# A change to a kernel

A Trainium2 kernel in Tile. Each change is traced through the code before it is run; then its result is given, and at the end why.

## The inputs

From the reference program:

~~~python
D_MODEL = 1024
BATCH = 1
SEQ = 1024
DEPTH = 2
GRID_W = 64
Q_BLOCK = 128
EPS = 1e-6
MIN_FORGET = 1e-20
A_HEADS = 6
A_KV_HEADS = 2
A_GROUP = A_HEADS // A_KV_HEADS
A_HEAD_DIM = 64
A_AXIS_DIM = A_HEAD_DIM // 2
ROPE_THETA = 10000.0
A_WIDTH = A_HEADS * A_HEAD_DIM
A_KV_WIDTH = A_KV_HEADS * A_HEAD_DIM
B_HEADS = 4
B_HEAD_DIM = 48
B_V_DIM = 2 * B_HEAD_DIM
B_QK_WIDTH = B_HEADS * 2 * B_HEAD_DIM
B_WIDTH = B_HEADS * B_V_DIM
C_HEADS = 4
C_KEY_DIM = 64
C_VAL_DIM = 64
C_KEY_WIDTH = C_HEADS * C_KEY_DIM
C_VAL_WIDTH = C_HEADS * C_VAL_DIM
C_CHUNK = 16
D_MIX = A_WIDTH + B_WIDTH + C_VAL_WIDTH
IN_SPLITS = (A_WIDTH, A_KV_WIDTH, A_KV_WIDTH,
             B_QK_WIDTH, B_QK_WIDTH, B_WIDTH,
             C_KEY_WIDTH, C_KEY_WIDTH, C_KEY_WIDTH, C_VAL_WIDTH, C_VAL_WIDTH)
IN_COLS = A_WIDTH + 2 * A_KV_WIDTH + 2 * B_QK_WIDTH + B_WIDTH + 3 * C_KEY_WIDTH + 2 * C_VAL_WIDTH
D_FF = 2816
CONV_W = 3
kernel_name = 'hymba_style_bidir_hybrid_trunk'
def setup_inputs(seed: int = 0) -> dict:
    key = jax.random.key(seed)
    ks = jax.random.split(key, 17)
    f32 = jnp.float32
    def nrm(k, shape, scale):
        return jax.random.normal(k, shape, f32) * scale
    def gain(k, shape):
        return 1.0 + 0.02 * jax.random.normal(k, shape, f32)
    return {
        'x': nrm(ks[0], (BATCH, SEQ, D_MODEL), 1.0),
        'attn_norm': gain(ks[1], (DEPTH, D_MODEL)),
        'w_in': nrm(ks[2], (DEPTH, D_MODEL, IN_COLS), D_MODEL ** -0.5),
        'a_q_norm': gain(ks[3], (DEPTH, A_HEAD_DIM)),
        'a_k_norm': gain(ks[4], (DEPTH, A_HEAD_DIM)),
        'b_q_norm': gain(ks[5], (DEPTH, B_HEAD_DIM)),
        'b_k_norm': gain(ks[6], (DEPTH, B_HEAD_DIM)),
        'b_lambda': nrm(ks[7], (DEPTH, 4, B_HEAD_DIM), 0.1),
        'b_sub_norm': gain(ks[8], (DEPTH, B_WIDTH)),
        'c_lb_logits': nrm(ks[9], (DEPTH, C_KEY_WIDTH), 0.5),
        'c_out_norm': gain(ks[10], (DEPTH, C_VAL_WIDTH)),
        'w_out': nrm(ks[11], (DEPTH, D_MIX, D_MODEL), D_MIX ** -0.5),
        'ffn_norm': gain(ks[12], (DEPTH, D_MODEL)),
        'w_up': nrm(ks[13], (DEPTH, D_MODEL, 2 * D_FF), D_MODEL ** -0.5),
        'conv_w': nrm(ks[14], (DEPTH, CONV_W, D_FF), CONV_W ** -0.5),
        'conv_b': nrm(ks[15], (DEPTH, D_FF), 0.02),
        'w_down': nrm(ks[16], (DEPTH, D_FF, D_MODEL), D_FF ** -0.5),
    }
def setup_inputs(seed=0):
    import zlib
    import numpy as np
    out = dict(_drawn_inputs(seed))
    spreads = {}
    factors = {'a_q_norm': 8.0,
     'a_k_norm': 8.0,
     'b_q_norm': 4.756,
     'b_k_norm': 4.95,
     'b_lambda': 2.768,
     'b_sub_norm': 4.349,
     'c_lb_logits': 3.367,
     'c_out_norm': 6.844,
     'ffn_norm': 2.848,
     'conv_b': 3.957}
    for name, (base, spread) in spreads.items():
        noise = np.random.default_rng([zlib.crc32(name.encode()), seed]).standard_normal(out[name].shape)
        drawn = base * np.exp(spread * noise) if base else spread * noise
        out[name] = __import__('jax').numpy.asarray(drawn.astype(out[name].dtype))
    for name, factor in factors.items():
        out[name] = (out[name] * factor).astype(out[name].dtype)
    return out
~~~

## The kernel

This version passes the check below. Parts that the changes do not touch are left out, as marked.

~~~python
import math
from contextlib import ExitStack
import concourse.bass as bass
import concourse.tile as tile
from concourse import mybir
from concourse._compat import with_exitstack
F32 = mybir.dt.float32
F32R = mybir.dt.float32r
F16 = mybir.dt.float16
U8 = mybir.dt.uint8
AF = mybir.ActivationFunctionType
ALU = mybir.AluOpType
AX = mybir.AxisListType.X
P = 128
D = 1024
T = 1024
KC = D // P
NT = T // P
DEPTH = 2
EPS = 1e-6
MIN_FORGET = 1e-20
D_FF = 2816
NFF = D_FF // P
NGRP = NFF // 2
LEVELS = (1, 2, 4, 8, 16, 32, 64)
A_H, A_KV, A_D = 6, 2, 64
B_H, B_D, B_V = 4, 48, 96
CIN = 256
PP_GA, PP_GF, PP_LB, PP_SUB = 0, 16, 32, 36
PP_CW, PP_CB, PP_N = 44, 44 + 2 * NFF * 3, 44 + 2 * NFF * 4
BR_GQ, BR_GK, BR_BQ, BR_BK, BR_CG, BR_LAM, BR_N = 0, 64, 128, 176, 224, 480, 672
NSLOT = 47
def run_ahead(main, side, ratio):
    due = 0.0
    for _ in main:
        due += ratio
        while due >= 1.0 and side is not None:
            due -= 1.0
            if next(side, False) is False:
                side = None
    if side is not None:
        for _ in side:
            pass
class Trunk:
    def __init__(self, ctx, tc, ins, out):
        self.tc, self.nc, self.i, self.out = tc, tc.nc, ins, out
        nc = tc.nc
        self.cp = ctx.enter_context(tc.tile_pool(name="const", bufs=1))
        self.u = ctx.enter_context(tc.tile_pool(name="u", bufs=NSLOT))
        self.sm = ctx.enter_context(tc.tile_pool(name="sm", bufs=4))
        self.lp = ctx.enter_context(tc.tile_pool(name="lp", bufs=1))
        self.dr = ctx.enter_context(tc.tile_pool(name="dr", bufs=1, space=bass.MemoryType.DRAM))
        self.ps2 = ctx.enter_context(tc.tile_pool(name="ps2", bufs=3, space=bass.MemoryType.PSUM))
        self.ps1 = ctx.enter_context(tc.tile_pool(name="ps1", bufs=2, space=bass.MemoryType.PSUM))
        self.n = 0
        def const(name, shape, dt=F32):
            t = self.cp.tile(shape, dt, name=name, tag=name)
            return t
        self.ident = const("ident", [P, P])
        nc.sync.dma_start(self.ident, ins["c_ident"])
        self.pp = const("pp", [P, PP_N])
        nc.sync.dma_start(self.pp, ins["p_pp"])
        self.identr = const("identr", [P, P], F32R)
        nc.vector.tensor_copy(self.identr, self.ident)
        self.ones = const("ones", [P, P])
        nc.vector.memset(self.ones, 1.0)
        self.mhalf = const("mhalf", [P, 64])
        nc.vector.memset(self.mhalf, -0.5)
        self.toep = const("toep", [P, 1920], F16)
        self.mask = const("mask", [P, 2, len(LEVELS), 64], U8)
        self.late_consts = False
        self.lbp = const("lbp", [P, DEPTH, 4])
    def slot(self, shape, dt=F32, name="u"):
        self.n += 1
        return self.u.tile(shape, dt, name=f"{name}_{self.n}", tag="u")
    def small(self, shape, dt=F32, name="s", bufs=None):
        self.n += 1
        return self.sm.tile(shape, dt, name=f"{name}_{self.n}", tag=name, bufs=bufs)
    def bank2(self, shape, dt=F32):
        self.n += 1
        return self.ps2.tile(shape, dt, name=f"pa_{self.n}", tag="pa")
    def bank1(self, shape, dt=F32):
        self.n += 1
        return self.ps1.tile(shape, dt, name=f"pb_{self.n}", tag="pb")
    def load_late_consts(self):
        nc = self.nc
        m = self.slot([P, 896], name="mtmp")
        nc.sync.dma_start(m, self.i["c_mask"])
        nc.gpsimd.tensor_copy(self.mask.rearrange("p d l t -> p (d l t)"), m)
        for j in range(2):
            w = self.slot([P, 960], name="ttmp")
            nc.sync.dma_start(w, self.i["c_toep"][j])
            nc.gpsimd.tensor_copy(self.toep[:, 960 * j : 960 * j + 960], w)
    def rsqrt(self, out, ss, n, shape):
        nc = self.nc
        nc.vector.tensor_scalar(out, ss, 1.0 / n, EPS, op0=ALU.mult, op1=ALU.add)
        w = 1
        for s in shape:
            w *= s
        e = self.mhalf[:, :w]
        nc.gpsimd.tensor_tensor(out, out, e, op=ALU.pow)
    def lower_bounds(self):
        nc = self.nc
        lg = self.pp[:, PP_LB : PP_LB + 4].rearrange("p (l q) -> p l q", l=2)
        mx = self.small([P, 2], name="lb_m", bufs=1)
        e = self.small([P, 2, 2], name="lb_e", bufs=1)
        s = self.small([P, 2], name="lb_s", bufs=1)
        nc.vector.tensor_tensor(mx, lg[:, 0, :], lg[:, 1, :], op=ALU.max)
        for l in range(2):
# ... lines 110 to 113 left out
        for l in range(2):
            nc.vector.tensor_tensor(e[:, l, :], e[:, l, :], s, op=ALU.mult)
        acc = self.small([P, 2], name="lb_a", bufs=1)
        nc.vector.tensor_copy(acc, e[:, 0, :])
        for l in range(2):
            if l:
                nc.vector.tensor_tensor(acc, acc, e[:, l, :], op=ALU.add)
            nc.vector.tensor_tensor(self.lbp[:, l, 0:2], acc, e[:, 0, :], op=ALU.subtract)
            nc.vector.tensor_scalar(self.lbp[:, l, 0:2], self.lbp[:, l, 0:2], 0.0, None, op0=ALU.max)
            nc.vector.tensor_scalar(self.lbp[:, l, 2:4], self.lbp[:, l, 0:2], -1.0, 1.0, op0=ALU.mult, op1=ALU.add)
    def norm(self, X, goff):
        nc = self.nc
        xh, xl = [], []
        acc = self.slot([P, T], name="ssq")
        for c in range(KC):
            g = self.pp[:, goff + c : goff + c + 1]
            h = self.slot([P, T], F32R, name="xh")
            lo = self.slot([P, T], F32R, name="xl")
            nc.scalar.activation(h, X[c], AF.Copy, scale=g)
            nc.vector.scalar_tensor_tensor(lo, X[c], g, h, op0=ALU.mult, op1=ALU.subtract)
            if c == 0:
# ... lines 135 to 141 left out
        ps = self.bank1([P, NT])
# ... lines 143 to 146 left out
        pb = self.bank2([P, T])
# ... lines 148 to 153 left out
        return xh, xl, r, rbc
    def piece(self, src, shape, hi_eng="act"):
        nc = self.nc
        w = self.slot(shape, name="wraw")
        nc.sync.dma_start(w, src)
        h = self.slot(shape, F32R, name="wh")
        lo = self.slot(shape, F32R, name="wl")
        if hi_eng == "act":
            nc.scalar.activation(h, w, AF.Copy)
        else:
            nc.vector.tensor_copy(h, w)
        nc.vector.tensor_tensor(lo, w, h, op=ALU.subtract)
        return h, lo
    def mm_feature_major(self, ps, wh, wl, xh, xl, ks):
        nc = self.nc
        n = len(ks)
        for j, k in enumerate(ks):
            for w, x, first, last in ((wh(k), xh[k], j == 0, False), (wh(k), xl[k], False, False), (wl(k), xh[k], False, j == n - 1)):
                for hf in range(2):
                    nc.tensor.matmul(ps[:, hf * 512 : hf * 512 + 512], w, x[:, hf * 512 : hf * 512 + 512], start=first, stop=last)
    def mm_token_major(self, ps, t, W, xh, xl, cols):
        nc = self.nc
        ts = slice(t * P, (t + 1) * P)
        for k in range(KC):
            wh, wl = W[k // 2]
            for x, w, first, last in ((xh[k], wh, k == 0, False), (xh[k], wl, False, False), (xl[k], wh, False, k == KC - 1)):
                nc.tensor.matmul(ps, x[:, ts], w[:, k % 2, :cols], start=first, stop=last)
    def weight_plan(self):
        i, plan = self.i, []
        for l in range(DEPTH):
            def group(name, cols):
                for j in range(4):
                    plan.append((i[name][l, j], [P, 2, cols]))
            def blocks(name, js):
                for j in js:
                    plan.append((i[name][l, j], [P, KC, P]))
# ... lines 190 to 205 left out
        self.raws = []
    def prefetch(self, n, raw=1):
        nc = self.nc
        want = min(len(self.plan), self.given + n + raw)
        while len(self.raws) < want:
            src, shape = self.plan[len(self.raws)]
            w = self.slot(shape, name="wraw")
            nc.sync.dma_start(w, src)
            self.raws.append(w)
            split = min(len(self.plan), self.given + n)
            while len(self.ready) < min(split, len(self.raws)):
                self.split_next()
        while len(self.ready) < min(len(self.plan), self.given + n):
            self.split_next()
    def split_next(self):
        nc = self.nc
        j = len(self.ready)
        w, shape = self.raws[j], self.plan[j][1]
        h = self.slot(shape, F32R, name="wh")
        lo = self.slot(shape, F32R, name="wl")
        nc.scalar.activation(h, w, AF.Copy)
        nc.vector.tensor_tensor(lo, w, h, op=ALU.subtract)
        self.ready.append((h, lo))
    def take(self, n=1):
        self.prefetch(n, 0)
        got = self.ready[self.given : self.given + n]
        self.given += n
        return got
    def layer_params(self, l):
        nc = self.nc
        br = self.lp.tile([P, BR_N], F32, name=f"br{l}", tag="br")
        nc.sync.dma_start(br, self.i["p_br"][l])
        self.br = br
        gb = self.lp.tile([P, 2, 2, 4, 48], F32, name=f"gb{l}", tag="gb")
        for pr in range(2):
# ... lines 241 to 246 left out
        self.gb = gb
# ... lines 248 to 250 left out
        lp = self.br[:, BR_LAM : BR_LAM + 192].rearrange("p (a b d) -> p a b d", a=2, b=2)
        pr = self.small([P, 2, 48], name="lam_p", bufs=1)
# ... lines 253 to 255 left out
        nc.vector.tensor_reduce(e, pr, axis=AX, op=ALU.add)
# ... lines 257 to 263 left out
    def proj_cvg(self, xh, xl, r):
        nc = self.nc
        W = self.take(4)
        V = [self.slot([P, NT, P], name="cv") for _ in range(2)]
        G = [self.slot([P, NT, P], name="cg") for _ in range(2)]
        for t2 in range(NT // 2):
            ps = self.bank2([P, 2, 512])
            sg = self.slot([P, 2, 256], name="csig")
            for b in range(2):
                t = 2 * t2 + b
                self.mm_token_major(ps[:, b, :], t, W, xh, xl, 512)
                for p in range(2):
                    nc.scalar.activation(V[p][:, t, :], ps[:, b, p * P : (p + 1) * P], AF.Copy, scale=r[:, t : t + 1])
                nc.scalar.activation(sg[:, b, :], ps[:, b, 256:512], AF.Sigmoid, scale=r[:, t : t + 1])
                for p in range(2):
                    o = 256 + p * P
                    nc.vector.scalar_tensor_tensor(G[p][:, t, :], ps[:, b, o : o + P], r[:, t : t + 1], sg[:, b, p * P : (p + 1) * P], op0=ALU.mult, op1=ALU.mult)
            if t2 >= 1:
                self.prefetch(t2, 1)
        for p in range(2):
            g = self.br[:, BR_CG + p * P : BR_CG + (p + 1) * P].unsqueeze(1).broadcast_to([P, NT, P])
            nc.gpsimd.tensor_tensor(G[p], G[p], g, op=ALU.mult)
        return V, G
    def proj_cz(self, l, p, xh, xl, rbc):
        nc = self.nc
        res = []
        for j in range(3):
            ((wh, wl),) = self.take()
            self.prefetch(1, 1)
            ps = self.bank2([P, T])
            self.mm_feature_major(ps, lambda k: wh[:, k, :], lambda k: wl[:, k, :], xh, xl, range(KC))
            z = self.slot([P, T], name="cz")
            nc.vector.tensor_tensor(z, ps, rbc, op=ALU.mult)
            if j == 0:
                s = self.slot([P, T], name="csg")
                nc.scalar.activation(s, z, AF.Sigmoid)
                nc.gpsimd.tensor_tensor(z, z, s, op=ALU.mult)
            else:
                nc.scalar.activation(z, z, AF.Sigmoid)
                nc.vector.tensor_scalar(z, z, self.lbp[:, l, 2 + p : 3 + p], self.lbp[:, l, p : p + 1], op0=ALU.mult, op1=ALU.add)
                nc.vector.tensor_scalar(z, z, MIN_FORGET, None, op0=ALU.max)
            res.append(z)
            yield
        self.cz = res
    def proj_a(self, xh, xl, r, tab):
        nc = self.nc
        W = self.take(4)
        out = []
        cgq, sgq, cgk, sgk = tab
        for t2 in range(NT // 2):
            ps = self.bank2([P, 2, 8, A_D])
            sq = self.slot([P, 2, 8, A_D], name="asq")
            for b in range(2):
                t = 2 * t2 + b
                self.mm_token_major(ps[:, b, :, :], t, W, xh, xl, 512)
                nc.scalar.activation(sq[:, b, :, :], ps[:, b, :, :], AF.Square, scale=r[:, t : t + 1])
                yield
            ss = self.small([P, 2, 8], name="ass")
            nc.vector.tensor_reduce(ss, sq, axis=AX, op=ALU.add)
            self.rsqrt(ss.rearrange("p b h -> p (b h)"), ss.rearrange("p b h -> p (b h)"), A_D, [16])
            nc.vector.tensor_tensor(ss, ss, r[:, 2 * t2 : 2 * t2 + 2].unsqueeze(2).broadcast_to([P, 2, 8]), op=ALU.mult)
            q = self.slot([P, 2, 8, A_D], name="aqk")
            s3 = sq
            nc.vector.tensor_tensor(q, ps, ss.unsqueeze(3).broadcast_to([P, 2, 8, A_D]), op=ALU.mult)
            tt = slice(2 * t2, 2 * t2 + 2)
            for hs, n, cg, sg in ((slice(0, 6), 6, cgq, sgq), (slice(6, 8), 2, cgk, sgk)):
                for b in range(2):
                    t = 2 * t2 + b
                    c_ = cg[:, t, :].unsqueeze(1).broadcast_to([P, n, A_D])
                    s_ = sg[:, t, :].unsqueeze(1).broadcast_to([P, n, A_D])
                    nc.gpsimd.tensor_tensor(s3[:, b, hs, :], q[:, b, hs, :], s_, op=ALU.mult)
                    nc.vector.tensor_tensor(q[:, b, hs, :], q[:, b, hs, :], c_, op=ALU.mult)
            nc.vector.tensor_tensor(q[:, :, :, 0:32], q[:, :, :, 0:32], s3[:, :, :, 32:64], op=ALU.add)
            nc.vector.tensor_tensor(q[:, :, :, 32:64], q[:, :, :, 32:64], s3[:, :, :, 0:32], op=ALU.add)
            out.append(q)
            self.prefetch(t2, 1)
        self.aqk = out
    def rope_tables(self, l):
        nc = self.nc
        cs = self.slot([P, 2, NT, A_D], name="rope")
        nc.sync.dma_start(cs, self.i["c_rope"])
        tq = self.slot([P, 2, NT, A_D], name="ropeq")
        tk = self.slot([P, 2, NT, A_D], name="ropek")
        for t, off, f in ((tq, BR_GQ, A_D**-0.5), (tk, BR_GK, 1.0)):
            g = self.br[:, off : off + A_D].unsqueeze(1).broadcast_to([P, NT, A_D])
            for j in range(2):
                nc.gpsimd.tensor_tensor(t[:, j], cs[:, j], g, op=ALU.mult)
            if f != 1.0:
                nc.gpsimd.tensor_scalar(t, t, f, 1.0, op0=ALU.mult, op1=ALU.mult)
        return tq[:, 0], tq[:, 1], tk[:, 0], tk[:, 1]
    def proj_b(self, pr, xh, xl, r):
        nc = self.nc
        W = self.take(4)
        out = []
        for t2 in range(NT // 2):
            ps = self.bank2([P, 2, 512])
            v = ps[:, :, :384].rearrange("p b (s d) -> p b s d", d=B_D)
            sq = self.slot([P, 2, 8, B_D], name="bsq")
            for b in range(2):
                t = 2 * t2 + b
                self.mm_token_major(ps[:, b, :384], t, W, xh, xl, 384)
                nc.scalar.activation(sq[:, b, :, :], v[:, b, :, :], AF.Square, scale=r[:, t : t + 1])
                yield
            ss = self.small([P, 2, 8], name="bss")
            nc.vector.tensor_reduce(ss, sq, axis=AX, op=ALU.add)
            self.rsqrt(ss.rearrange("p b h -> p (b h)"), ss.rearrange("p b h -> p (b h)"), B_D, [16])
            nc.vector.tensor_tensor(ss, ss, r[:, 2 * t2 : 2 * t2 + 2].unsqueeze(2).broadcast_to([P, 2, 8]), op=ALU.mult)
            q = self.slot([P, 2, 8, B_D], name="bqk")
            nc.vector.tensor_tensor(q, v, ss.unsqueeze(3).broadcast_to([P, 2, 8, B_D]), op=ALU.mult)
            g = self.gb[:, pr].rearrange("p j s d -> p (j s d)").unsqueeze(1).broadcast_to([P, 2, 384])
            qf = q.rearrange("p b s d -> p b (s d)")
            nc.gpsimd.tensor_tensor(qf, qf, g, op=ALU.mult)
            out.append(q)
            self.prefetch(t2, 1)
        self.bqk[pr] = out
    def proj_v(self, xh, xl, r):
        nc = self.nc
        W = self.take(4)
        self.v = []
        for t2 in range(NT // 2):
            ps = self.bank2([P, 2, 512])
            for b in range(2):
                t = 2 * t2 + b
                self.mm_token_major(ps[:, b, :], t, W, xh, xl, 512)
                v = self.slot([P, T], F32R, name="v")
                av = v[:, 0:256].rearrange("p (g s d) -> p g s d", g=2, s=2)
                pa = ps[:, b, 0:128].rearrange("p (g d) -> p g d", g=2)
                rt = r[:, t : t + 1]
                nc.scalar.activation(av[:, :, 0, :], pa, AF.Copy, scale=rt)
                nc.scalar.activation(v[:, 256:640], ps[:, b, 128:512], AF.Copy, scale=rt)
                nc.vector.scalar_tensor_tensor(av[:, :, 1, :], pa, rt, av[:, :, 0, :], op0=ALU.mult, op1=ALU.subtract)
                nc.vector.scalar_tensor_tensor(v[:, 640:1024], ps[:, b, 128:512], rt, v[:, 256:640], op0=ALU.mult, op1=ALU.subtract)
                self.v.append(v)
                yield
    def recurrence(self, p, V, G):
        nc = self.nc
        q, ff, fb = self.cz
        F = (ff, fb)
        KX, QP, TT = [], [], []
        for d in range(2):
            k = self.slot([P, T], name="kx")
            nc.vector.tensor_scalar(k, F[d], -1.0, 1.0, op0=ALU.mult, op1=ALU.add)
            KX.append(k)
        ks = self.slot([P, T], name="ksum")
        nc.gpsimd.tensor_tensor(ks, KX[0], KX[1], op=ALU.add)
        for d in range(2):
            x = self.slot([P, T], name="qp")
            nc.vector.tensor_tensor(x, q, F[d], op=ALU.mult)
            QP.append(x)
            TT.append(self.slot([P, T], name="tt"))
        yield
        A = []
        for hd in range(2):
            rows = slice(hd * 64, hd * 64 + 64)
            ps = self.bank2([P, NT, P])
            for c in range(NT):
                cs = slice(c * P, (c + 1) * P)
                nc.tensor.matmul(ps[:, c, :], ks[rows, cs], q[rows, cs], start=True, stop=True)
            a = self.slot([P, T], name="ca")
            nc.scalar.activation(a, ps.rearrange("p c t -> p (c t)"), AF.Copy)
            A.append(a)
            yield
        cur = [F[0], F[1]]
        off = 0
        for li, h in enumerate(LEVELS):
            nb = 64 // h
            for d in range(2):
                side = 1 - d
                qv = QP[d].rearrange("p (n w h) -> p n w h", w=2, h=h)
                for hd in range(2):
                    rows = slice(hd * 64, hd * 64 + 64)
                    ps = self.bank1([P, NT, nb, h])
                    for c in range(NT):
                        nc.tensor.matmul(
                            ps[:, c, :, :],
                            KX[d][rows, c * P : (c + 1) * P],
                            qv[rows, c * nb : (c + 1) * nb, side, :],
                            start=True,
                            stop=True,
                        )
                    av = A[hd].rearrange("p (c n w h) -> p c n w h", c=NT, w=2, h=h)[:, :, :, side, :]
                    m = self.mask[:, d, li, :].rearrange("p (n h) -> p n h", h=h).unsqueeze(1).broadcast_to([P, NT, nb, h])
                    nc.vector.copy_predicated(av, m, ps)
                    yield
                kv = KX[d].rearrange("p (n w h) -> p n w h", w=2, h=h)
                tv = cur[d].rearrange("p (n w) -> p n w", w=2)
                nn = T // (2 * h)
                bc = [tv[:, :, w].unsqueeze(2).broadcast_to([P, nn, h]) for w in range(2)]
                nc.vector.tensor_tensor(kv[:, :, d, :], kv[:, :, d, :], bc[1 - d], op=ALU.mult)
                nc.gpsimd.tensor_tensor(qv[:, :, 1 - d, :], qv[:, :, 1 - d, :], bc[d], op=ALU.mult)
                nx = TT[d][:, off : off + nn]
                nc.vector.tensor_tensor(nx, tv[:, :, 0], tv[:, :, 1], op=ALU.mult)
                cur[d] = nx
                yield
            off += T // (2 * h)
        KT = []
        for d in range(2):
            kt = self.slot([P, NT, P], name="kt")
            for c4 in range(2):
                ps = self.bank1([P, 4, P])
                for j in range(4):
                    c = 4 * c4 + j
                    nc.tensor.transpose(ps[:, j, :], KX[d][:, c * P : (c + 1) * P], self.ident)
                nc.scalar.activation(kt[:, 4 * c4 : 4 * c4 + 4, :], ps, AF.Copy)
            KT.append(kt)
            yield
        S = self.slot([P, 2, NT, 64], name="cs")
        for d in range(2):
            ps = self.bank1([P, NT, 64])
            order = list(range(NT - 1)) if d == 0 else list(range(NT - 1, 0, -1))
            for c in order:
                for hd in range(2):
                    rows = slice(hd * 64, hd * 64 + 64)
                    nc.tensor.matmul(ps[rows, c, :], KT[d][:, c, rows], V[:, c, rows], start=True, stop=True)
            for j, c in enumerate(order):
                to = c + 1 if d == 0 else c - 1
                if j == 0:
                    nc.vector.tensor_copy(S[:, d, to, :], ps[:, c, :])
                else:
                    nc.vector.scalar_tensor_tensor(S[:, d, to, :], S[:, d, c, :], cur[d][:, c : c + 1], ps[:, c, :], op0=ALU.mult, op1=ALU.add)
            yield
        ps = self.bank2([P, 2, NT, 64])
        for c in range(NT):
            cs = slice(c * P, (c + 1) * P)
            for hd in range(2):
                rows = slice(hd * 64, hd * 64 + 64)
                terms = [(A[hd][:, cs], V[:, c, rows])]
                if c > 0:
                    terms.append((QP[0][rows, cs], S[rows, 0, c, :]))
                if c < NT - 1:
                    terms.append((QP[1][rows, cs], S[rows, 1, c, :]))
                for j, (a, b) in enumerate(terms):
                    nc.tensor.matmul(ps[:, hd, c, :], a, b, start=j == 0, stop=j == len(terms) - 1)
            if c % 2:
                yield
        sq = self.slot([P, 2, NT, 64], name="csq")
        nc.scalar.activation(sq, ps, AF.Square)
        ss = self.small([P, 2, NT], name="css")
        nc.vector.tensor_reduce(ss, sq, axis=AX, op=ALU.add)
        sf = ss.rearrange("p h c -> p (h c)")
        self.rsqrt(sf, sf, 64, [16])
        o = self.slot([P, NT, 2, 64], name="co")
        nc.vector.tensor_tensor(o.rearrange("p c h v -> p h c v"), ps, ss.unsqueeze(3).broadcast_to([P, 2, NT, 64]), op=ALU.mult)
        of = o.rearrange("p c h v -> p c (h v)")
        nc.gpsimd.tensor_tensor(of, of, G, op=ALU.mult)
        yield
        pt = self.bank2([P, NT, P])
        for c in range(NT):
            nc.tensor.transpose(pt[:, c, :], of[:, c, :], self.ident)
        O = self.slot([P, T], name="oc")
        nc.scalar.activation(O, pt.rearrange("p c t -> p (c t)"), AF.Copy)
        self.O[6 + p] = O
        yield
    def stack(self, srcs, rows):
        nc = self.nc
        ps = self.bank2([P, NT, P], F32R)
        for t in range(NT):
            nc.tensor.transpose(ps[:rows, t, :], srcs[t], self.identr)
        o = self.slot([P, T], F32R, name="stk")
        nc.scalar.activation(o[:rows, :], ps[:rows].rearrange("p c t -> p (c t)"), AF.Copy)
        return o
    def split(self, out, src, n, w, dup):
        nc = self.nc
        if dup:
            src = src.unsqueeze(2).broadcast_to([P, n, 2, w])
            hi, lo = out[:, :, 0:2, :], out[:, :, 2:4, :]
        else:
            hi, lo = out[:, :, 0, :], out[:, :, 1, :]
        nc.scalar.activation(hi, src, AF.Copy)
        nc.vector.tensor_tensor(lo, src, hi, op=ALU.subtract)
    def prep_a(self):
        sq, sk = [], []
        for t in range(NT):
            src = self.aqk[t // 2][:, t % 2]
            s = self.slot([P, 6, 2, A_D], F32R, name="asq")
            self.split(s, src[:, 0:6, :], 6, A_D, False)
            sq.append(s)
            if t % 2 == 0:
                k = self.slot([P, 2, 2, 4, A_D], F32R, name="ask")
            self.split(k[:, t % 2], src[:, 6:8, :], 2, A_D, True)
            sk.append(k[:, t % 2])
        flat = lambda v: v.rearrange("p a d -> p (a d)")
        self.akk, self.aq = [], []
        for g in range(A_KV):
            self.akk.append([self.stack([flat(s[:, g, 2 * w : 2 * w + 2, :]) for s in sk], 2 * A_D) for w in range(2)])
            for h in range(3):
                self.aq.append(self.stack([flat(s[:, 3 * g + h]) for s in sq], 2 * A_D))
    def prep_b(self, h):
        src = self.bqk[h // 2]
        j = 4 * (h % 2)
        sq, sk = [], []
        for t in range(NT):
            v = src[t // 2][:, t % 2]
            if t % 4 == 0:
                q = self.slot([P, 4, 2, 2, B_D], F32R, name="bsq")
            if t % 2 == 0:
                k = self.slot([P, 2, 2, 4, B_D], F32R, name="bsk")
            self.split(q[:, t % 4], v[:, j : j + 2, :], 2, B_D, False)
            self.split(k[:, t % 2], v[:, j + 2 : j + 4, :], 2, B_D, True)
            sq.append(q[:, t % 4])
            sk.append(k[:, t % 2])
        flat = lambda v: v.rearrange("p a d -> p (a d)")
        q = [self.stack([flat(s[:, i]) for s in sq], 2 * B_D) for i in range(2)]
        k = [[self.stack([flat(s[:, i, 2 * w : 2 * w + 2, :]) for s in sk], 2 * B_D) for w in range(2)] for i in range(2)]
        return q, k
    def scores(self, q, kk, rows, t):
        nc = self.nc
        ps = self.bank2([P, T])
        for hf in range(2):
            hs = slice(hf * 512, hf * 512 + 512)
            for w in range(2):
                nc.tensor.matmul(ps[:, hs], q[:rows, t * P : (t + 1) * P], kk[w][:rows, hs], start=w == 0, stop=w == 1)
        return ps
    def weigh(self, Pt, acc, m, passes):
        nc = self.nc
        for k2 in range(NT // 2):
            ps = self.bank2([P, 2, 4, P])
            for kk in range(2):
                k = 2 * k2 + kk
                for t in range(4):
                    nc.tensor.transpose(ps[:, kk, t, :], Pt[t][:, k * P : (k + 1) * P], self.ident)
            pf = ps.rearrange("p k t q -> p (k t q)")
            hi = self.slot([P, 2, 512], F32R, name="pth")
            lo = self.slot([P, 2, 512], F32R, name="ptl")
            hf, lf = hi.rearrange("p k q -> p (k q)"), lo.rearrange("p k q -> p (k q)")
            nc.scalar.activation(hf, pf, AF.Copy)
            nc.vector.tensor_tensor(lf, pf, hf, op=ALU.subtract)
            for kk in range(2):
                k = 2 * k2 + kk
                ops = [(s, (hi, lo)[w][:, kk, :]) for s, w in passes(k)]
                for j, (s, x) in enumerate(ops):
                    nc.tensor.matmul(acc, s, x, start=k == 0 and j == 0, stop=k == NT - 1 and j == len(ops) - 1)
    def attend_a(self, h):
        nc = self.nc
# ... lines 598 to 600 left out
        O = self.O[c]
        for qh in range(2):
            Pt = []
            for t in range(4 * qh, 4 * qh + 4):
                ps = self.scores(self.aq[h], self.akk[g], 2 * A_D, t)
                nm = self.small([P, 1], name="nm")
                nc.vector.tensor_reduce(nm, ps, axis=AX, op=ALU.max, negate=True)
                e = self.slot([P, T], name="pa")
                z = self.small([P, 1], name="z")
                nc.scalar.activation(e, ps, AF.Exp, bias=nm, accum_out=z)
                nc.vector.reciprocal(z, z)
                nc.gpsimd.tensor_scalar(e, e, z, 1.0, op0=ALU.mult, op1=ALU.mult)
                Pt.append(e)
            acc = self.bank1([P, 512])
            self.weigh(Pt, acc, P, lambda k: [(self.v[k][:, g * P : (g + 1) * P], w) for w in range(2)])
            me = slice(64 * (h % 2), 64 * (h % 2) + 64)
            ot = slice(64 - 64 * (h % 2), 128 - 64 * (h % 2))
            tmp = self.slot([P, 512], name="oat")
            nc.scalar.activation(tmp[me, :], acc[ot, :], AF.Copy)
            nc.vector.tensor_tensor(O[me, qh * 512 : qh * 512 + 512], acc[me, :], tmp[me, :], op=ALU.add)
    def attend_b(self, h, qk, nlam, gsub):
        nc = self.nc
        q, k = qk
        slope = 2.0 ** (-8.0 * (h + 1) / B_H)
        if h == 0:
            for j in range(3):
# ... lines 627 to 649 left out
            def passes(kt):
                vh = self.v[kt][:, 256 + h * B_V : 256 + (h + 1) * B_V]
                vl = self.v[kt][:, 640 + h * B_V : 640 + (h + 1) * B_V]
                return [(vh, 0), (vh, 1), (vl, 0)]
# ... lines 654 to 675 left out
    def out_proj(self, X):
# ... lines 677 to 686 left out
        for c in range(KC):
            ((wh, wl),) = self.take()
            self.prefetch(1, 1)
            ps = self.bank2([P, T])
            self.mm_feature_major(ps, lambda k: wh[:, k, :], lambda k: wl[:, k, :], mh, ml, order)
            nc.vector.tensor_tensor(X[c], X[c], ps, op=ALU.add)
    def ffn(self, l, X):
        nc = self.nc
        xh, xl, r, rbc = self.norm(X, PP_GF + l * KC)
        pend = None
        for g in range(NGRP):
            H = []
            for j in range(2):
                f = 2 * g + j
                H.append(self.ff_chunk(l, f, xh, xl, rbc))
            if pend is not None:
                self.down(X, pend)
            pend = H
        self.down(X, pend)
    def ff_chunk(self, l, f, xh, xl, rbc):
# ... lines 707 to 711 left out
        for j in range(2):
            ((wh, wl),) = self.take()
            self.prefetch(1, 1)
            ps = self.bank2([P, T])
            self.mm_feature_major(ps, lambda k: wh[:, k, :], lambda k: wl[:, k, :], xh, xl, range(KC))
            pss.append(ps)
            if j == 0:
                g = self.slot([P, T], name="g")
                nc.vector.tensor_tensor(g, ps, rbc, op=ALU.mult)
                t = self.slot([P, T], name="t")
                nc.gpsimd.tensor_scalar(t, g, w[1], cb, op0=ALU.mult, op1=ALU.add)
                nc.vector.scalar_tensor_tensor(t[:, 1:], g[:, : T - 1], w[0], t[:, 1:], op0=ALU.mult, op1=ALU.add)
                nc.vector.scalar_tensor_tensor(t[:, : T - 1], g[:, 1:], w[2], t[:, : T - 1], op0=ALU.mult, op1=ALU.add)
                nc.scalar.activation(t, t, AF.Gelu)
                nc.gpsimd.tensor_tensor(t, t, rbc, op=ALU.mult)
        nc.vector.tensor_tensor(t, t, pss[1], op=ALU.mult)
        h = self.slot([P, T], F32R, name="hh")
        lo = self.slot([P, T], F32R, name="hl")
        nc.scalar.activation(h, t, AF.Copy)
        nc.vector.tensor_tensor(lo, t, h, op=ALU.subtract)
        return h, lo
    def down(self, X, H):
        nc = self.nc
        hh, hl = [a for a, _ in H], [b for _, b in H]
        W = self.take(2)
        self.prefetch(1, 1)
        for c in range(KC):
            wh, wl = W[c // 4]
            cs = slice((c % 4) * P, (c % 4) * P + P)
            ps = self.bank2([P, T])
            self.mm_feature_major(ps, lambda k: wh[:, k, cs], lambda k: wl[:, k, cs], hh, hl, range(2))
            nc.vector.tensor_tensor(X[c], X[c], ps, op=ALU.add)
    def layer(self, l, X, last):
        nc = self.nc
        self.layer_params(l)
        xh, xl, r, rbc = self.norm(X, PP_GA + l * KC)
        if l == 0:
            back = self.i["xT"]
            self.load_late_consts()
            self.lower_bounds()
        else:
            back = self.spill
            for c in range(KC):
                nc.sync.dma_start(back[c], X[c])
        self.O, self.bqk = [None] * KC, [None, None]
        V, G = self.proj_cvg(xh, xl, r)
        for _ in self.proj_cz(l, 0, xh, xl, rbc):
            pass
        tab = self.rope_tables(l)
        side = self.recurrence(0, V[0], G[0])
        run_ahead(self.proj_a(xh, xl, r, tab), side, 6)
        for _ in self.proj_cz(l, 1, xh, xl, rbc):
            pass
        side = self.recurrence(1, V[1], G[1])
        def main():
            for pr in range(2):
                yield from self.proj_b(pr, xh, xl, r)
            yield from self.proj_v(xh, xl, r)
        run_ahead(main(), side, 6)
        nlam, gsub = self.lam(l)
        self.prep_a()
        qkb = [None] * B_H
        for h in range(A_H):
            if h == 4:
                qkb[0] = self.prep_b(0)
            self.attend_a(h)
        for h in range(B_H):
            if h + 1 < B_H:
                qkb[h + 1] = self.prep_b(h + 1)
            self.attend_b(h, qkb[h], nlam, gsub)
            qkb[h] = None
        self.prefetch(1, 1)
        X = []
        for c in range(KC):
            x = self.slot([P, T], name="X")
            nc.sync.dma_start(x, back[c])
            X.append(x)
        self.out_proj(X)
        self.ffn(l, X)
        return X
    def run(self):
        nc = self.nc
        X = []
        for c in range(KC):
            x = self.slot([P, T], name="X")
            nc.sync.dma_start(x, self.i["xT"][c])
            X.append(x)
        self.weight_plan()
        self.spill = self.dr.tile([KC, P, T], F32, name="spill")
        for l in range(DEPTH):
            X = self.layer(l, X, l == DEPTH - 1)
        for c in range(KC):
            nc.sync.dma_start(self.out[c], X[c])
@with_exitstack
def kernel_body(ctx: ExitStack, tc: tile.TileContext, ins: dict, out: bass.AP):
    Trunk(ctx, tc, ins, out).run()
def _constants():
# ... lines 809 to 812 left out
    pos = np.stack([seq // 64, seq % 64], -1).astype(f)
    ang = (pos[..., None] * inv).astype(f).reshape(T, 32)
    c, s = np.cos(ang).astype(f), np.sin(ang).astype(f)
    rope = np.stack([np.concatenate([c, c], 1), np.concatenate([s, -s], 1)], 0)
    rope = rope.reshape(2, NT, P, A_D).transpose(2, 0, 1, 3)
    p = np.arange(P)[:, None]
    toep = -np.abs(p + 896 - np.arange(1920)[None, :])
    mask = np.zeros((P, 2, len(LEVELS), 64), np.uint8)
    tok = np.arange(P)
    for li, h in enumerate(LEVELS):
        blk, side = tok // (2 * h), (tok // h) % 2
        for d in range(2):
# ... lines 825 to 833 left out
def _layout(x, attn_norm, w_in, a_q_norm, a_k_norm, b_q_norm, b_k_norm, b_lambda, b_sub_norm,
            c_lb_logits, c_out_norm, w_out, ffn_norm, w_up, conv_w, conv_b, w_down):
    import numpy as np
    L = DEPTH
# ... lines 838 to 841 left out
    def blocks(w, cols):
        v = w[:, :, cols].reshape(L, KC, P, len(cols) // P, P)
        return v.transpose(0, 3, 2, 1, 4)
    def group(w, cols):
        v = w[:, :, cols].reshape(L, 4, 2, P, len(cols))
        return v.transpose(0, 1, 3, 2, 4)
# ... lines 848 to 851 left out
    for pr in range(2):
        a[f"w_b{2 * pr}{2 * pr + 1}"] = group(w_in, np.concatenate([r(k, 96, 96 * h) for h in (2 * pr, 2 * pr + 1) for k in ("bq", "bk")]))
    a["w_v"] = group(w_in, np.concatenate([r("av", P), r("bv", 384)]))
    rows = [np.arange(384)]
# ... lines 856 to 874 left out
def kernel(**inputs):
# ... lines 876 to 880 left out
    ins = {k: nc.dram_tensor(k, v.shape, mybir.dt.from_np(v.dtype), kind="ExternalInput").ap() for k, v in arrays.items()}
    out = nc.dram_tensor("outT", (KC, P, T), F32, kind="ExternalOutput").ap()
# ... lines 883 to 888 left out
~~~

## The check

Each version is built for the chip and then run in the instruction-level simulator with its race detector on. The run must end, and the outputs must be finite and agree with the reference within bounds. A version can fail by a data race, a semaphore race, a deadlock, NaN or inf, wrong values, a read of memory that it has not written, or a refusal by the build. The simulator fills memory that was never written with NaN and refuses most reads of bytes that still belong to an earlier tile. Tile gives a tile its slot at its first write; tiles of one tag take their slots in the order in which the code first writes them, while other ready work may be reordered; a deadlock over slots is found when the kernel is built.

## Change 1, to the kernel above

~~~diff
--- before.py
+++ after.py
@@ -64,6 +64,10 @@
         nc.vector.tensor_copy(self.identr, self.ident)
         self.ones = const("ones", [P, P])
         nc.vector.memset(self.ones, 1.0)
+        self.hsel = const("hsel", [P, 2])
+        nc.vector.memset(self.hsel, 0.0)
+        for j in range(2):
+            nc.vector.memset(self.hsel[64 * j : 64 * j + 64, j : j + 1], 1.0)
         self.mhalf = const("mhalf", [P, 64])
         nc.vector.memset(self.mhalf, -0.5)
         self.toep = const("toep", [P, 1920], F16)
@@ -336,7 +340,8 @@
             nc.vector.tensor_tensor(q[:, :, :, 0:32], q[:, :, :, 0:32], s3[:, :, :, 32:64], op=ALU.add)
             nc.vector.tensor_tensor(q[:, :, :, 32:64], q[:, :, :, 32:64], s3[:, :, :, 0:32], op=ALU.add)
             out.append(q)
-            self.prefetch(t2, 1)
+            if t2 >= 2:
+                self.prefetch(1, 1)
         self.aqk = out
     def rope_tables(self, l):
         nc = self.nc
@@ -407,55 +412,62 @@
         ks = self.slot([P, T], name="ksum")
         nc.gpsimd.tensor_tensor(ks, KX[0], KX[1], op=ALU.add)
         for d in range(2):
-            x = self.slot([P, T], name="qp")
-            nc.vector.tensor_tensor(x, q, F[d], op=ALU.mult)
-            QP.append(x)
+            for hf in range(2):
+                x = self.slot([P, 2, 512], name="qp")
+                hs = slice(hf * 512, hf * 512 + 512)
+                for hd in range(2):
+                    rows, other = slice(hd * 64, hd * 64 + 64), slice(64 - hd * 64, 128 - hd * 64)
+                    nc.gpsimd.memset(x[other, hd, :], 0.0)
+                    nc.vector.tensor_tensor(x[rows, hd, :], q[rows, hs], F[d][rows, hs], op=ALU.mult)
+                QP.append(x)
             TT.append(self.slot([P, T], name="tt"))
-        yield
+            yield
+        nc.vector.tensor_tensor(ks, ks, q, op=ALU.mult)
+        ps = self.bank1([P, NT, 2])
+        for c in range(NT):
+            nc.tensor.matmul(ps[:, c, :], ks[:, c * P : (c + 1) * P], self.hsel, start=True, stop=True)
+        dv = self.small([P, NT, 2], name="cdv", bufs=2)
+        nc.vector.tensor_copy(dv, ps)
         A = []
         for hd in range(2):
-            rows = slice(hd * 64, hd * 64 + 64)
-            ps = self.bank2([P, NT, P])
-            for c in range(NT):
-                cs = slice(c * P, (c + 1) * P)
-                nc.tensor.matmul(ps[:, c, :], ks[rows, cs], q[rows, cs], start=True, stop=True)
-            a = self.slot([P, T], name="ca")
-            nc.scalar.activation(a, ps.rearrange("p c t -> p (c t)"), AF.Copy)
-            A.append(a)
+            a = self.slot([P, NT, P], name="ca")
+            nc.gpsimd.tensor_tensor(
+                a, self.ident.unsqueeze(1).broadcast_to([P, NT, P]), dv[:, :, hd : hd + 1].broadcast_to([P, NT, P]), op=ALU.mult
+            )
+            A.append(a.rearrange("p c t -> p (c t)"))
             yield
         cur = [F[0], F[1]]
         off = 0
         for li, h in enumerate(LEVELS):
             nb = 64 // h
+            nn = T // (2 * h)
             for d in range(2):
                 side = 1 - d
-                qv = QP[d].rearrange("p (n w h) -> p n w h", w=2, h=h)
-                for hd in range(2):
-                    rows = slice(hd * 64, hd * 64 + 64)
-                    ps = self.bank1([P, NT, nb, h])
-                    for c in range(NT):
-                        nc.tensor.matmul(
-                            ps[:, c, :, :],
-                            KX[d][rows, c * P : (c + 1) * P],
-                            qv[rows, c * nb : (c + 1) * nb, side, :],
-                            start=True,
-                            stop=True,
-                        )
-                    av = A[hd].rearrange("p (c n w h) -> p c n w h", c=NT, w=2, h=h)[:, :, :, side, :]
-                    m = self.mask[:, d, li, :].rearrange("p (n h) -> p n h", h=h).unsqueeze(1).broadcast_to([P, NT, nb, h])
-                    nc.vector.copy_predicated(av, m, ps)
+                qv = [QP[2 * d + hf].rearrange("p e (n w h) -> p e n w h", w=2, h=h) for hf in range(2)]
+                for hf in range(2):
+                    ps = self.bank1([P, 4, 2, nb, h])
+                    for c in range(4):
+                        k = (4 * hf + c) * P
+                        nc.tensor.matmul(ps[:, c], KX[d][:, k : k + P], qv[hf][:, :, c * nb : (c + 1) * nb, side, :], start=True, stop=True)
+                    m = self.mask[:, d, li, :].rearrange("p (n h) -> p n h", h=h).unsqueeze(1).broadcast_to([P, 4, nb, h])
+                    for hd in range(2):
+                        av = A[hd][:, hf * 512 : hf * 512 + 512].rearrange("p (c n w h) -> p c n w h", c=4, w=2, h=h)[:, :, :, side, :]
+                        nc.vector.copy_predicated(av, m, ps[:, :, hd])
                     yield
                 kv = KX[d].rearrange("p (n w h) -> p n w h", w=2, h=h)
                 tv = cur[d].rearrange("p (n w) -> p n w", w=2)
-                nn = T // (2 * h)
-                bc = [tv[:, :, w].unsqueeze(2).broadcast_to([P, nn, h]) for w in range(2)]
-                nc.vector.tensor_tensor(kv[:, :, d, :], kv[:, :, d, :], bc[1 - d], op=ALU.mult)
-                nc.gpsimd.tensor_tensor(qv[:, :, 1 - d, :], qv[:, :, 1 - d, :], bc[d], op=ALU.mult)
+                nc.vector.tensor_tensor(kv[:, :, d, :], kv[:, :, d, :], tv[:, :, 1 - d].unsqueeze(2).broadcast_to([P, nn, h]), op=ALU.mult)
+                for hf in range(2):
+                    for hd in range(2):
+                        rows = slice(hd * 64, hd * 64 + 64)
+                        f = tv[rows, hf * nn // 2 : (hf + 1) * nn // 2, d].unsqueeze(2).broadcast_to([64, nn // 2, h])
+                        x = qv[hf][rows, hd, :, side, :]
+                        nc.gpsimd.tensor_tensor(x, x, f, op=ALU.mult)
                 nx = TT[d][:, off : off + nn]
                 nc.vector.tensor_tensor(nx, tv[:, :, 0], tv[:, :, 1], op=ALU.mult)
                 cur[d] = nx
                 yield
-            off += T // (2 * h)
+            off += nn
         KT = []
         for d in range(2):
             kt = self.slot([P, NT, P], name="kt")
@@ -488,10 +500,10 @@
             for hd in range(2):
                 rows = slice(hd * 64, hd * 64 + 64)
                 terms = [(A[hd][:, cs], V[:, c, rows])]
-                if c > 0:
-                    terms.append((QP[0][rows, cs], S[rows, 0, c, :]))
-                if c < NT - 1:
-                    terms.append((QP[1][rows, cs], S[rows, 1, c, :]))
+                for d in range(2):
+                    if (d == 0 and c > 0) or (d == 1 and c < NT - 1):
+                        x = QP[2 * d + c // 4]
+                        terms.append((x[:, hd, (c % 4) * P : (c % 4) * P + P], S[:, d, c, :]))
                 for j, (a, b) in enumerate(terms):
                     nc.tensor.matmul(ps[:, hd, c, :], a, b, start=j == 0, stop=j == len(terms) - 1)
             if c % 2:
~~~

### Trace

1. Hunks in order.
 - `__init__`: const tile `hsel` [P, 2], 8 bytes per partition; three vector memsets.
 - `proj_a`: `self.prefetch(t2, 1)` becomes `prefetch(1, 1)` for `t2 >= 2` only; tag `u`.
 - `recurrence` setup: QP goes from 2 to 4 tiles [P, 2, 512] of tag `u`. `ks` is multiplied by `q` in place. A `pb` bank [P, NT, 2], a small tile `cdv` and a new A follow.
 - Level loop: `pb` tiles [P, 4, 2, nb, h], matmuls over 128 rows, per-head copies and per-head GpSimd updates.
 - Output terms: new QP indices, and S over all partitions.

2. `hsel` holds 0 everywhere, then 1 at rows 64j..64j+63, column j. All of it is written before any matmul reads it, and Tile orders the overlapping vector writes. The matmul `ks[:, 128 cols]` against `hsel` gives [128, 2], eight times into 64 bytes of one bank. Each group has `start=True, stop=True`, so a `start` that clears the bank's bits hurts no open sum; the Trainium skill (PSUM page) says bits are cleared, not data. `dv` copies all 16 columns.

3. Are all QP bytes written? For hd=0, `rows`=0..63 and `other`=64..127; for hd=1 the reverse. Each `x[:, hd, :]` thus gets zeros in one half and q·F in the other, 512 columns each. The d, hf order of the appends gives index 2d+hf, which is what `QP[2 * d + hf]` reads. GpSimd zeroes bytes the vector writes never touch, and both are SBUF. Covered.

4. Does A keep its meaning? The old A held `ks`·`q` for every pair, and the levels overwrote pairs in different halves of a block. Over h = 1..64 each off-diagonal pair in a 128 chunk falls at exactly one level, d=0 or d=1 by its order; undecayed values left off the diagonal would have been wrong in the passing kernel. The mask's filling lines are partly left out, but its use and slices are unchanged. Only the diagonal survives: the sum over a head's 64 rows of (k0+k1)·q, which is `dv[t, c, hd]`. `ident` times `dv` over partition p puts it at (p, c, p), with finite zeros elsewhere. `dv` comes from PSUM through VectorE, so GpSimd reads SBUF only.

5. Level matmuls. First level h=1, nb=64: `qv[hf]` is [P, 2, 256, 2, 1]; chunk c=0 takes n 0..63, c=3 takes 192..255. The output `ps[:, c]` is [P, 2, 64, 1], 128 columns; four chunks make 512 fp32 = 2 KiB, one bank. Middle h=8: nb=8, n=32, c=3 takes 24..31. Last h=64: nb=1, n=4, c=3 takes 3. `k = (4 * hf + c) * P` spans 0..896. Contraction over 128 rows meets zeros for the other head, and KX is finite, so the products add zero. The copy's shapes are all [P, 4, nb, h]; `av` for hf=1 starts at column 512.

6. Decay update. Old: `qv` side 1-d times `bc[d]`. New: side = 1-d, factor `tv[rows, hf*nn//2 : (hf+1)*nn//2, d]`. At h=1, nn=512: 0..255 and 256..511 against n=256. At h=64, nn=8: 0..3 and 4..7 against n=4. Zero halves are not touched. Operands start on the same partition, 0 or 64. `nn` moved above the d loop, and `off += nn` is the same number. The in-place writes follow the level's matmuls under Tile's WAR tracking. The GpSimd neighbours write disjoint (hf, hd) regions and each Q7 core keeps to its own partitions, so the stale-read warning of the skill's GPSIMD page does not bite.

7. Output terms. c=5, d=1: `QP[3]`, columns 128..255, which are tokens 640..767: right. S[:, d, c, :] has both row halves written, since `ps[rows, c, :]` is filled for hd 0 and 1. S[.,0,0] and S[.,1,7] stay unwritten; the conditions `c > 0` and `c < NT - 1` skip them. Other-head rows of S meet zero QP rows.

8. Does the slot pool of 47 still turn over? In `proj_a`: xh, xl 16, V and G 4, tables 2, W 8 = 30, plus rbc if it is a slot (lines left out). Recurrence in the levels: KX 2, QP 4, TT 2, A 2 = 10 (was 8). Old after t2=2: 30+8+3 `aqk`+5 prefetched = 46, then sq 47. New: 30+10+3+3 = 46, then sq 47. The thinner prefetch pays exactly for the two QP slots. Early, at t2=0, with q, F and ks alive: 30+3+1+2+1+4 = 41.

9. `proj_b` keeps `prefetch(t2, 1)`. Fixed: 16 + V1, G1 2 + O 1 + aqk 4 + W 8 = 31; recurrence 10 = 41. After t2=1: bqk 2 and prefetched 3 = 46; at t2=2 sq makes 47 and q 48. Is that a deadlock?

10. The 8 W slots are held only by token-major matmuls, which need a `pa` bank and no `u` slot. With three `pa` buffers, the t2=3 tile is available while the t2=2 tile waits for q, so matmuls t=6 and 7 can be scheduled and release W. The old code reached 31+8+3+6 = 48 in the t2=2 prefetch as well, and that count resolves the same way. The t2=2 prefetch now peaks at 50, and W's 8 cover it. Before t2=2 the new peak is 47.

11. Later points: recurrence(1) yields 2+2+42 before KT, so KT comes in steps 47 and 48, at the end of pr=0, where W is dead. At pr=1, t2=0: 23+8+bqk 4+(QP 4, A 2, KT 2, TT 2) = 45, sq 46, S 47. It fits. Then KT and TT go.

12. PSUM stays at 3×2+2 banks; the A products left `pa`, and `dv`'s bank frees after one copy. SBUF grows by about 32 bytes for `hsel` and 128 for `cdv`; the total cannot be formed, since small tiles in the left-out lines are unseen.

13. Weighing: indices, zero halves, the diagonal and state terms agree with the old mathematics, and every new access is tracked by Tile. The riskiest spot is slot pressure from four QP tiles, where `self.prefetch(1, 1)` in `proj_a` and the free `pa` buffer in `proj_b` close it. The forecast is a pass, with a slot deadlock as the remaining doubt.

Verdict before the run: it passes the check (chance of passing: 84 in 100).

### Result

The version deadlocked.

~~~text
DeadlockException: Deadlock detected!
Tile gb1_11159 (needed by I-11160, InstTensorScalarPtr from kernel.py::250) is waiting for a slot of tag 'gb' of pool 'lp' (bufs=1); all of that tag's slots are held by gb0_111.
Tile wh_259_2122 (needed by I-2124, InstActivation from kernel.py::230) is waiting for a slot of tag 'u' of pool 'u' (bufs=47); all of that tag's slots are held by aqk_129_889, aqk_141_1038, aqk_153_1187, aqk_173_1356, bqk_229_1829, bqk_242_1971, bqk_257_2117, ca_220_1741, ca_221_1743, cg_67_278, cv_65_276, kx_210_1703, oc_182_1476, qp_212_1707, qp_213_1712, qp_215_1718, qp_216_1723, tt_214_1717, tt_217_1728, wh_195_1600, wh_200_1660, wh_202_1664, wh_205_1670, wh_244_1976, wl_196_1601, wl_201_1661, wl_203_1665, wl_206_1671, wl_245_1977, wraw_243_1974, wraw_258_2120, xh_10_129, xh_12_134, xh_15 [cut]
Tile pb_273_2258 (needed by I-2259, InstMatmult from kernel.py::478) is waiting for a slot of tag 'pb' of pool 'ps1' (bufs=2); all of that tag's slots are held by pb_270_2245, pb_271_2251.
If the tiles on a line above must be live at the same time, raise bufs= for their tag or give some of them another tag.
  line 895, in kernel: with tile.TileContext(nc) as tc:
~~~

## Trying a fix

Steps 9 and 10 found this fault. The u line stops `wh_259` in the `t2=2` prefetch of `proj_b` while all four `wh`/`wl` pairs from `wh_195` to `wl_206` stay held: the early W release did not happen. Prefetching only at `t2=3` needs none; gb and pb lines follow.

~~~diff
--- before.py
+++ after.py
@@ -380,5 +380,6 @@
             nc.gpsimd.tensor_tensor(qf, qf, g, op=ALU.mult)
             out.append(q)
-            self.prefetch(t2, 1)
+            if t2 == 3:
+                self.prefetch(t2, 1)
         self.bqk[pr] = out
     def proj_v(self, xh, xl, r):
~~~

At `t2=3` of the first `proj_b` the count is 31 fixed, 10 for the recurrence and 3 `bqk`, 44; `bsq` and two `kt` reach 47 with nothing released early. W then dies, leaving 37 with the fourth `bqk`, and prefetch plus `take` reach 45; `bsq` and `cs` end at 47. That second peak is tight, and a later deadlock or a numerical fault that this one hid could still show, but a pass is likely. Chance of passing: 83 in 100.

The patched version passed the check.

The build now orders every instruction and the outputs agree; it was not run on a chip. The patch cures the fault and keeps every change to `recurrence`. It gives up the prefetches at `t2=0`, `t2=1` and `t2=2` of both `proj_b` passes; the one at `t2=0` loaded a single raw tile. The forecast's "prefetch plus `take` reach 45" is where they settle: the last raw, alive beside its new pair, makes 46 first.

## Why change 1 failed

The rule is stated under "The check": tiles of one tag are first written in the order of the code, so `u` tiles behind a waiting one wait too, even where other work is ready. Before the change `recurrence` held two `qp` tiles fewer, and the one split of the `t2=2` prefetch, the second of the pass, ended at 47, exactly the pool, instead of 49. Why W stays held the message does not say.

On a chip. The build stops while the instructions are being ordered, so no program exists and nothing reaches a chip.

The trace in hindsight. Step 10 went wrong. It found the place and closed it with "matmuls t=6 and 7 can be scheduled and release W", which the build did not bear out, though no `pa` tile is reported waiting. Steps 9 and 10 also sent the wait to the wrong tile, with "q 48" and "waits for q": `sq` is dead after `tensor_reduce`, so q got its slot.

Its two sums, 48 before and 50 after, were right. One early release (`kx_209`, absent from the held list) makes them 47 and 49, on either side of the limit; "that count resolves the same way" ignored those two slots. Walking on to the `bsq` of t2=3 would have shown `u` tiles queued behind the split, on which both the recurrence and the projection depend. In the patched version step 11's later counts held. Step 13 repeats step 10's assumption as the closing line.

Step 6 reaches a right end by a wrong reason in "each Q7 core keeps to its own partitions": the cores are counted from the operand's start partition, 0 or 64 here. It holds because the (hf, hd) regions are disjoint and each region is updated from the same start partition at every level.

To carry over. When a change keeps more tiles of a nearly full shared tag alive across interleaved generators, count live slots at each first write of that tag. Where a tile's last readers come later in the code than that write, do not count on its release unless those readers are shown to run while every later tile of the tag waits; `kx_209` was released so, the W tiles were not.
